# A change to a kernel

A Trainium2 kernel in Tile. Each change is traced through the code before it is run; then its result is given, and at the end why.

## The inputs

From the reference program:

~~~python
D_MODEL = 1024
BATCH = 1
SEQ = 512
DEPTH = 1
CHUNK = 64
N_META = 16
Q_BLOCK = 128
EPS = 1e-6
GLA_HEADS = 4
GLA_DK = 64
GLA_DV = 128
GLA_GATE_RANK = 16
GLA_TAU = 16.0
GLA_QK = GLA_HEADS * GLA_DK
GLA_VW = GLA_HEADS * GLA_DV
MLA_HEADS = 4
MLA_Q_RANK = 256
MLA_KV_RANK = 128
MLA_NOPE = 128
MLA_ROPE = 64
MLA_V = 128
MLA_OUT = MLA_HEADS * MLA_V
ROPE_BASE = 10000.0
D_MIX = GLA_VW + MLA_OUT
IN_WIDTHS = (GLA_QK, GLA_QK, GLA_VW, GLA_VW, GLA_GATE_RANK, MLA_Q_RANK, MLA_KV_RANK, MLA_ROPE)
D_IN = sum(IN_WIDTHS)
N_GROUPS = 8
EXPERTS_PER_GROUP = 8
N_EXPERTS = N_GROUPS * EXPERTS_PER_GROUP
TOP_K = 2
D_EXPERT = 512
MOE_BLOCK = 128
HG_HEADS = 8
HG_DK = 64
HG_DV = 64
HG_WIDTH = HG_HEADS * HG_DK
CONV_WIDTH = 512
CONV_K = 3
N_BRANCH = 2
PEER_HEADS = 8
PEER_NKEYS = 128
PEER_N = PEER_NKEYS * PEER_NKEYS
PEER_QDIM = 256
PEER_HALF = PEER_QDIM // 2
PEER_TOPK = 16
PEER_BLOCK = 128
IN_SPLITS = [HG_WIDTH] * 4 + [CONV_WIDTH] * 3 + [N_BRANCH * D_MODEL]
def setup_inputs(seed=0):
    out = dict(first_inputs(seed))
    for name, value in second_inputs(seed + 1).items():
        if name != "x":
            out[name + "_2"] = value
    return out
def setup_inputs(seed=0):
    import zlib
    import numpy as np
    out = dict(_drawn_inputs(seed))
    spreads = {}
    factors = {'mla_q_norm': 4.65,
     'mla_kv_norm': 3.791,
     'router_group_b': 11.61,
     'router_expert_b': 12.656,
     'hg_lb_logits_2': 4.142,
     'hg_out_norm_g_2': 12.171,
     'norm_final_g_2': 23.859,
     'gla_b_a': 3.236,
     'gla_out_norm': 6.238,
     'ffn_norm': 3.574,
     'norm_ffn_g_2': 10.805}
    for name, (base, spread) in spreads.items():
        noise = np.random.default_rng([zlib.crc32(name.encode()), seed]).standard_normal(out[name].shape)
        drawn = base * np.exp(spread * noise) if base else spread * noise
        out[name] = __import__('jax').numpy.asarray(drawn.astype(out[name].dtype))
    for name, factor in factors.items():
        out[name] = (out[name] * factor).astype(out[name].dtype)
    return out
~~~

## The kernel

This version passes the check below. Parts that the changes do not touch are left out, as marked.

~~~python
# ... lines 1 to 6 stand in the diff
from concourse import mybir
from concourse._compat import with_exitstack
FT = mybir.dt.float32
FR = mybir.dt.float32r
BF = mybir.dt.bfloat16
F16 = mybir.dt.float16
I32 = mybir.dt.int32
U32 = mybir.dt.uint32
I8 = mybir.dt.int8
AF = mybir.ActivationFunctionType
OP = mybir.AluOpType
AX = mybir.AxisListType
PS = bass.MemoryType.PSUM
D = 1024
T = 512
NM = 16
L = T + NM
# ... lines 24 to 37 left out
CONSTS = ["ident", "ones", "chunk_causal", "before", "blk4", "ones64"]
class K:
    pass
def split(k, pool, src, shape, tag, bufs, tags=None):
# ... lines 42 to 45 left out
    nc.scalar.activation(hi, src, AF.Copy)
    nc.vector.tensor_tensor(lo, src, hi.bitcast(FT), op=OP.subtract)
    return hi, lo
def mm3(k, outs, wh, wl, xh, xl, first=True, last=True):
    nc = k.nc
    kc = wh.shape[1]
    for c in range(kc):
        for n, (w, x) in enumerate(((wh, xh), (wh, xl), (wl, xh))):
            for o, s in outs:
                nc.tensor.matmul(o, w[:, c, :], x[:, c, s], start=first and c == 0 and n == 0,
                                 stop=last and c == kc - 1 and n == 2)
def phase_a(k):
    tc, nc, I = k.tc, k.nc, k.I
# ... lines 59 to 61 left out
    with ExitStack() as ctx:
        sb = ctx.enter_context(tc.tile_pool(name="a_sb", bufs=1, reuse_waits="tile"))
        wk = ctx.enter_context(tc.tile_pool(name="a_wk", bufs=2, reuse_waits="tile"))
        pools = ctx.enter_context(ExitStack())
        ps = pools.enter_context(tc.tile_pool(name="a_ps", bufs=2, reuse_waits="tile", space=PS))
        def pm(n=1, parts=128):
            if n == 1:
                t = ps.tile([128, 512], FT, name="mm", tag="mm", bufs=4)
            else:
                t = ps.tile([128, 2, 512], FT, name="uu", tag="uu", bufs=2)
            return t
# ... lines 73 to 91 left out
        for c in range(8):
            g = gain("mix_norm", c)
            nc.scalar.activation(xh[:, c], hT[:, c], AF.Copy, scale=g)
# ... lines 95 to 106 left out
        nc.scalar.activation(r2, pss[:, :, :HL], AF.Sqrt, scale=1.0 / D, bias=k.eps)
# ... lines 108 to 110 left out
        for j in range(5):
            t0 = NM + 128 * j if j < 4 else 0
            nc.tensor.transpose(pc[:, j * 16:j * 16 + 16], rstd[0:16, t0:t0 + 128], k.ident[0:16, 0:16])
# ... lines 114 to 116 left out
        def evac(dst, p, s=None):
            if s is None:
# ... lines 119 to 170 left out
        for c in range(2):
            last = bx(c)[:, :, 63:64]
# ... lines 173 to 178 left out
            nc.vector.tensor_tensor(el[:, X0].rearrange("p (a b) -> p a b", b=64),
                                    last.to_broadcast([128, 8, 64]), bx(c), op=OP.subtract)
# ... lines 181 to 188 left out
        pv = [pm() for _ in range(4)] + [pm(2)[:, 0]]
# ... lines 190 to 197 left out
        for j in range(5):
            pr = 128 if j < 4 else NM
            nc.scalar.activation(vz[:pr, j], pv[j][:pr], AF.Copy, scale=rcol[:pr, j:j + 1])
        def latent(z, n, cols, norm):
# ... lines 202 to 209 left out
            rs = wk.tile([128, L], FT, name="rs", tag="t528", bufs=5)
            if cols == L:
                nc.scalar.activation(rs.rearrange("p (a b) -> p a b", a=2), p[:, :, :HL], AF.Sqrt,
                                     scale=1.0 / n, bias=k.eps)
            else:
                nc.scalar.activation(rs[:, :cols], p[:, 0], AF.Sqrt, scale=1.0 / n, bias=k.eps)
            nc.vector.reciprocal(rs[:, :cols], rs[:, :cols])
            hl = sb.tile([128, 2, kc, cols], FR, name=norm, tag="s5" if kc == 1 else "s8")
            hi, lo = hl[:, 0], hl[:, 1]
            for c in range(kc):
                y = wk.tile([128, L], FT, name="y", tag="t528", bufs=5)[:, :cols]
                nc.vector.scalar_tensor_tensor(y, z[c], gain(norm, c), rs[:, :cols], op0=OP.mult, op1=OP.mult)
                nc.scalar.activation(hi[:, c], y, AF.Copy)
# ... lines 223 to 232 left out
        def turned():
            for j in range(5):
                t0, n = (NM + 128 * j, 128) if j < 4 else (0, NM)
                p = pm()
                for c in range(2):
                    nc.tensor.transpose(p[:n, 128 * c:128 * c + 128], k2[:, c, t0:t0 + n], k.ident)
# ... lines 239 to 254 left out
        def gla(h):
            c, a = h // 2, h % 2
            rows = slice(64 * a, 64 * a + 64)
            p = pm()
            for j in range(4):
                s = slice(128 * j, 128 * j + 128)
                nc.tensor.matmul(p[:, s], ke[rows, c, s], qz[rows, c, s], start=True, stop=True)
# ... lines 262 to 265 left out
            po = pm()
            for j in range(4):
                nc.tensor.matmul(po[:, 128 * j:128 * j + 128], vz[:, j, 128 * h:128 * h + 128], att[:, j],
                                 start=True, stop=False, skip_group_check=True)
                for i in range(2):
                    s = slice(128 * j + 64 * i, 128 * j + 64 * i + 64)
                    nc.tensor.matmul(po[:, s], S[rows, c, 2 * j + i], qz[rows, c, s], start=False, stop=True,
                                     skip_group_check=True)
            sq = wk.tile([128, T], FT, name="sqo", tag="t528", bufs=5)
            nc.scalar.activation(sq, po, AF.Square)
# ... lines 276 to 282 left out
            nc.vector.tensor_tensor(y, y, po, op=OP.mult)
# ... lines 284 to 301 left out
        for j in range(5):
# ... lines 303 to 306 left out
            pr = 128 if j < 4 else NM
            nc.scalar.activation(vm[:pr, j], p[:pr], AF.Copy)
# ... lines 309 to 314 left out
        def mla_in(h):
# ... lines 316 to 318 left out
            nc.scalar.activation(kn[:, h].rearrange("p (a b) -> p a b", a=2), p[:, :, :HL], AF.Copy)
# ... lines 320 to 336 left out
        def gla_split(h):
            nc.scalar.activation(gy[:, 0, h], sr[:, h], AF.Copy)
# ... lines 339 to 343 left out
        def mla_scores(h, j):
            a, c = h % 2, h // 2
            rows = slice(64 * a, 64 * a + 64)
# ... lines 347 to 350 left out
            for n, (i, a0, a1) in enumerate(parts):
                nc.tensor.matmul(p[:, i, :a1 - a0], qn[:, h, q], kn[:, h, a0:a1], start=True, stop=False,
                                 skip_group_check=True)
                nc.tensor.matmul(p[:, i, :a1 - a0], qr[rows, c, q], kr[rows, a0:a1], start=False,
                                 stop=False, skip_group_check=True)
            i, a0, a1 = parts[-1]
            nc.tensor.matmul(p[:, i, a1 - a0 - 64:a1 - a0], mrow, nrow, start=False, stop=True,
                             skip_group_check=True)
# ... lines 359 to 371 left out
        def mla_out(h, j, P, po):
            pt = pm()
            pt2 = pm()
            nc.tensor.transpose(pt2[:NM, 0:128], P[:, 0:NM], k.ident)
            for kt in range(j + 1):
                nc.tensor.transpose(pt[:, 128 * kt:128 * kt + 128], P[:, NM + 128 * kt:NM + 128 * kt + 128], k.ident)
            PT = wk.tile([128, 5, 128], FT, name="PT", tag="PT", bufs=2)
            nc.scalar.activation(PT[:, 0:j + 1], pt[:, 0:128 * (j + 1)].rearrange("p (a b) -> p a b", b=128), AF.Copy)
            nc.vector.tensor_copy(PT[:NM, 4], pt2[:NM, 0:128])
            o = po[:, 128 * j:128 * j + 128]
            e = slice(128 * h, 128 * h + 128)
            for kt in range(j + 1):
                nc.tensor.matmul(o, vm[:, kt, e], PT[:, kt], start=kt == 0, stop=False, skip_group_check=True)
            nc.tensor.matmul(o, vm[:NM, 4, e], PT[:NM, 4], start=False, stop=True, skip_group_check=True)
        wo = [k.load(I["w_out"][i], [128, 2, 1024]) for i in range(2)]
        def gla_out(u):
            o = slice(128 * u, 128 * u + 128)
            wh, wl = (wk.tile([128, 4, 128], FR, name=f"wo{n}", tag=f"w8{n}", bufs=2) for n in "hl")
            for i in range(2):
                c = slice(2 * i, 2 * i + 2)
                nc.scalar.activation(wh[:, c], wo[i][:, :, o], AF.Copy)
# ... lines 393 to 398 left out
        ahead, Ps = 2, {}
        GA, GO = {1: 3}, [2, 4, 6, 8, 10, 12, 14, 16]
        for i in range(len(steps) + ahead):
# ... lines 402 to 408 left out
            if i >= ahead:
                h, j = steps[i - ahead]
                if j == 0:
                    po = ps.tile([128, 512], FT, name="mm", tag="mm", bufs=4)
                mla_out(h, j, Ps.pop(i - ahead), po)
                if j == 3:
                    nc.scalar.activation(Y[:, h], po, AF.Copy)
                if h < 3 and j == 0:
                    mla_in(h + 1)
        pools.close()
        ps8 = ctx.enter_context(tc.tile_pool(name="a_ps8", bufs=1, reuse_waits="tile", space=PS))
        po = [ps8.tile([128, 512], FT, name=f"po{u}") for u in range(8)]
        for c in range(4):
# ... lines 422 to 425 left out
            for u in range(8):
                o = slice(128 * u, 128 * u + 128)
                for n, (a, y) in enumerate(((wh, yh), (wh, yl), (wl, yh))):
                    nc.tensor.matmul(po[u], a[:, o], y, start=c == 0 and n == 0, stop=c == 3 and n == 2)
# ... lines 430 to 435 left out
def col_sums(k, out, xs, t0s=(0, 128, 256, 384)):
# ... lines 437 to 444 left out
    tt, ts = nc.vector.tensor_tensor, nc.vector.tensor_scalar
# ... lines 446 to 448 left out
    tt(t, y, y, op=OP.mult)
    tt(t, t, v, op=OP.mult)
# ... lines 451 to 459 left out
def phase_b(k):
    tc, nc, I = k.tc, k.nc, k.I
# ... lines 462 to 464 left out
    with ExitStack() as ctx:
        sb = ctx.enter_context(tc.tile_pool(name="b_sb", bufs=1, reuse_waits="tile"))
        wk = ctx.enter_context(tc.tile_pool(name="b_wk", bufs=2, reuse_waits="tile"))
        ps = ctx.enter_context(tc.tile_pool(name="b_ps", bufs=1, reuse_waits="tile", space=PS))
        k.ring2 = (ctx.enter_context(tc.tile_pool(name="b_ring", bufs=10, reuse_waits="tile")), 10)
        def pm(tag="m", bufs=2):
            return ps.tile([128, 512], FT, name="p" + tag, tag=tag, bufs=bufs)
# ... lines 472 to 485 left out
        tt, ts, stt = nc.vector.tensor_tensor, nc.vector.tensor_scalar, nc.vector.scalar_tensor_tensor
        act = nc.scalar.activation
        gb = k.vecs[:, VOFF["ffn_norm"]:VOFF["ffn_norm"] + 8, None].to_broadcast([128, 8, 72])
        tt(wr, wr, gb, op=OP.mult)
# ... lines 490 to 505 left out
        def rows(c4):
# ... lines 507 to 531 left out
        tt(t8, gl, bc(col(0), 8), op=OP.is_equal)
# ... lines 533 to 536 left out
        tt(t9, io8, bc(col(1), 8), op=OP.not_equal)
# ... lines 538 to 547 left out
        o1 = sb.tile([128, 4, 64], FT, name="o1")
        o2 = sb.tile([128, 4, 64], FT, name="o2")
# ... lines 550 to 552 left out
        tt(mask, o1, o2, op=OP.add)
# ... lines 554 to 567 left out
        def gather(g, place=place, late=False):
            sg = wk.tile([128, 4, 4, 32], BF, name="sg", bufs=2)
            for j in range(4):
                behind.append(tt(sg[:, j], place[:, j, 4 * g:4 * g + 4, None].to_broadcast([128, 4, 32]), io32,
                                 op=OP.is_equal).ins)
            xs = wk.tile([128, 8, 128], FT, name="xs", bufs=2)
            def part(c4):
                p = pm("x", 2)
                for c in range(4):
                    o = slice(512 * c4 + 128 * c, 512 * c4 + 128 * c + 128)
                    for j in range(4):
                        for n, u in enumerate(u3):
                            nc.tensor.matmul(p[:, 128 * c:128 * c + 128], u[:, j, o], sg[:, j],
                                             start=j == 0 and n == 0, stop=j == 3 and n == 2)
                for c in range(4):
                    act(xs[:, 4 * c4 + c], p[:, 128 * c:128 * c + 128], AF.Copy, scale=gain("ffn_norm", 4 * c4 + c))
            def finish():
                part(1)
                pa = pm("m", 2)
                for j in range(4):
                    nc.tensor.matmul(pa[:, 0:17], sg[:, j], aux[:, j, g], start=j == 0, stop=j == 3)
                ga = wk.tile([128, 4], FT, name="ga", bufs=2)
                t = wk.tile([128, 17], FT, name="gt", bufs=2)
                nc.vector.tensor_copy(t, pa[:, 0:17])
                t3 = t[:, 0:12].rearrange("p (a b) -> p a b", a=3)
                stt(t3, t3, 1.0, k.blk4[:, None, :].to_broadcast([128, 3, 4]), op0=OP.mult, op1=OP.mult,
                    accum_out=ga[:, 0:1])
                tt(ga[:, 2:4], t[:, 12:15:2], t[:, 13:16:2], op=OP.add)
                tt(ga[:, 1:2], ga[:, 3:4], t[:, 16:17], op=OP.add)
                st = flat("st", FR)
                ts(st, io1, ga[:, 2:3], None, op0=OP.is_equal)
                return ga, st
            part(0)
            return xs, finish if late else finish()
        def experts(g, nxt, after=None, which=None, early=()):
            xs, fin = nxt
            pg, pu = pm("g", 1), pm("r", 1)
            for p, n in ((pg, "expert_gate"), (pu, "expert_up")):
                for half in range(2):
                    ws, early = early or [k.load(I[n][4 * g + e, half], [128, 4, 512], which) for e in range(4)], ()
                    for c in range(4):
                        for e in range(4):
                            s = slice(32 * e, 32 * e + 32)
                            nc.tensor.matmul(p[s], xs[:, 4 * half + c, s], ws[e][:, c], start=half == 0 and c == 0,
                                             stop=half == 1 and c == 3, skip_group_check=True)
                    fin = fin() if callable(fin) else fin
            ga, st = fin
            hd = flat("hd")
            act(hd, pg, AF.Silu, scale=ga[:, 1:2])
            stt(hd, pu, ga[:, 1:2], hd, op0=OP.mult, op1=OP.mult)
            nxt = None if after is None else gather(after)
            p = pm("m", 2)
            for f in range(4):
                nc.tensor.transpose(p[:, 128 * f:128 * f + 128], hd[:, 128 * f:128 * f + 128], k.ident)
            ht = flat("ht").rearrange("p (a b) -> p a b", a=4)
            act(ht, p.rearrange("p (a b) -> p a b", a=4), AF.Copy)
            pd = [pm("x", 2) for _ in range(2)]
            for half in range(2):
                ws = [k.load(I["expert_down"][4 * g + e, half], [128, 2, 1024], which) for e in range(4)]
                for f in range(2):
                    for n in range(2):
                        for e in range(4):
                            s = slice(32 * e, 32 * e + 32)
                            nc.tensor.matmul(pd[n][s], ht[:, 2 * half + f, s], ws[e][:, f, 512 * n:512 * n + 512],
                                             start=half == 0 and f == 0, stop=half == 1 and f == 1,
                                             skip_group_check=True)
            yh = wk.tile([128, D], FR, name="yh", bufs=1)
            yl = wk.tile([128, D], FR, name="yl", bufs=1)
            for n in range(2):
                o = slice(512 * n, 512 * n + 512)
                nc.scalar.activation(yh[:, o], pd[n], AF.Copy, scale=ga[:, 0:1])
                stt(yl[:, o], pd[n], ga[:, 0:1], yh[:, o].bitcast(FT), op0=OP.mult, op1=OP.subtract)
# ... lines 640 to 645 left out
        nxt = gather(0, late=True)
        with tc.issue_after(behind[-1]):
            rows(1)
# ... lines 649 to 658 left out
            tt(o1, o1, bc(col(5), 64), op=OP.mult)
            tt(o2, o2, bc(col(6), 64), op=OP.mult)
            tt(o1, o1, o2, op=OP.add)
            rp = sb.tile([128, 3, 4], BF, name="rp")
            rest = sb.tile([128, 4], FT, name="rrest")
            nc.vector.tensor_copy(rp[:, 0], rstd)
            tt(rest, rstd, rp[:, 0], op=OP.subtract)
            nc.vector.tensor_copy(rp[:, 1], rest)
            tt(rp[:, 2], rest, rp[:, 1], op=OP.subtract)
            o1g, o2g = (o.rearrange("p j (g e) -> p j g e", e=4) for o in (o1, o2))
            for j in range(4):
# ... lines 670 to 675 left out
                for n in range(3):
                    nc.gpsimd.tensor_copy(aux[:, j, :, 14 + n:15 + n], rp[:, n, j:j + 1, None].to_broadcast([128, G, 1]))
# ... lines 678 to 686 left out
        _, vals = nc.values_load_multi_w_load_instructions(
# ... lines 688 to 691 left out
        with tc.For_i(0, vals[0], 1):
            ts(rest, rest, -32.0, None, op0=OP.add)
            for g in range(G):
                experts(g, gather(g, rest), which=2)
        experts(G - 1, gather(G - 1), early=early)
    k.ring2 = (None, 0)
LEVELS = (1, 2, 4, 8, 16, 32)
def phase_c(k):
    tc, nc, I = k.tc, k.nc, k.I
    gain = lambda n, c: k.vecs[:, VOFF[n] + c:VOFF[n] + c + 1]
    tt, ts, stt = nc.vector.tensor_tensor, nc.vector.tensor_scalar, nc.vector.scalar_tensor_tensor
    act = nc.scalar.activation
    hx = k.hT[:, :, NM:]
    with ExitStack() as ctx:
        sb = ctx.enter_context(tc.tile_pool(name="c_sb", bufs=1, reuse_waits="tile"))
        wk = ctx.enter_context(tc.tile_pool(name="c_wk", bufs=2, reuse_waits="tile"))
        ps = ctx.enter_context(tc.tile_pool(name="c_ps", bufs=1, reuse_waits="tile", space=PS))
        k.ring2 = (ctx.enter_context(tc.tile_pool(name="c_ring", bufs=2, reuse_waits="tile")), 2)
        hg = ctx.enter_context(ExitStack())
        hp = hg.enter_context(tc.tile_pool(name="c_hg", bufs=2, reuse_waits="tile"))
        def pm(tag="m", bufs=4):
            return ps.tile([128, 512], FT, name="p" + tag, tag=tag, bufs=4)
# ... lines 714 to 716 left out
        gg = sb.tile([128, 2, 8], FT, name="gg")
        g1, g2 = (k.vecs[:, VOFF[n]:VOFF[n] + 8] for n in ("final_norm", "norm_mix_g_2"))
        tt(gg[:, 0], g1, g1, op=OP.mult)
        tt(gg[:, 1], g1, g2, op=OP.mult)
        sums = [pm("h") for _ in range(2)]
        for c in range(8):
            act(xh[:, c], hx[:, c], AF.Copy, scale=gg[:, 1, c:c + 1])
            stt(xl[:, c], hx[:, c], gg[:, 1, c:c + 1], xh[:, c].bitcast(FT), op0=OP.mult, op1=OP.subtract)
# ... lines 725 to 727 left out
            group_sums(k, sums[1], c, sq, gg[:, 0, c:c + 1])
        pt = pm("h")
        for i in range(2):
            t = tmp("sums")
            (act(t, sums[i], AF.Copy) if i else nc.vector.tensor_copy(t, sums[i]))
            group_cols(k, t, pt[:, 4 * i:4 * i + 4])
        rc = sb.tile([128, 3, 4], FT, name="rc")
        ts(rc[:, 0], pt[:, 0:4], 1.0 / D, EPS, op0=OP.mult, op1=OP.add)
# ... lines 736 to 738 left out
        ts(rc[:, 1], rc[:, 1], 1.0 / D, EPS, op0=OP.mult, op1=OP.add)
# ... lines 740 to 743 left out
        act(r12[:, 0], p, AF.Copy)
# ... lines 745 to 779 left out
        pv = [pm() for _ in range(4)]
# ... lines 781 to 789 left out
        for j in range(4):
            act(v[:, j], pv[j], AF.Copy, scale=rc[:, 2, j:j + 1])
# ... lines 792 to 814 left out
        def conv(i):
            p = unit("cc", i)
            a = tmp("cc")
            act(a, p, AF.Copy)
# ... lines 819 to 834 left out
        def hg_core(i, z):
            q, kk, b = z["q"], z["k"], z["b"]
            last = c64(b)[:, :, 63:64]
# ... lines 838 to 840 left out
            tt(c64(k2), last.to_broadcast([128, 8, 64]), c64(b), op=OP.subtract)
# ... lines 842 to 847 left out
            for j in range(4):
                nc.tensor.transpose(p[:, 128 * j:128 * j + 128], k2[:, 128 * j:128 * j + 128], k.ident)
            k2t = hp.tile([128, 4, 128], FT, name="k2t", bufs=1)
            act(k2t, p.rearrange("p (a b) -> p a b", a=4), AF.Copy)
# ... lines 852 to 867 left out
            def scores(n, kx, m, t0, d=None):
                w = lambda t: t.rearrange("p (x y) -> p x y", y=2 * m)[:, :, t0:t0 + m]
                qx = qxs[n % 2]
                for a in range(2):
                    r = slice(64 * a, 64 * a + 64)
                    o = qx[r, a].rearrange("p (x y) -> p x y", y=m)
                    if d is None:
# ... lines 875 to 900 left out
            po = pm("h", 4)
            for j in range(4):
                for a in range(2):
                    nc.tensor.matmul(po[64 * a:64 * a + 64, 128 * j:128 * j + 128],
                                     v[:, j, 128 * i + 64 * a:128 * i + 64 * a + 64], acc[:, 2 * j + a], start=True,
                                     stop=False, skip_group_check=True)
                for c in (2 * j, 2 * j + 1):
                    if c:
                        s = slice(64 * c, 64 * c + 64)
                        nc.tensor.matmul(po[:, s], S[:, c], qe[:, s], start=False, stop=True, skip_group_check=True)
            sq = tmp("sq2")
            act(sq, po, AF.Square, scale=0.125)
            p2 = pm("h", 4)
            nc.tensor.matmul(p2, k.ones64, sq, start=True, stop=True)
            rs = tmp("rs2")
            act(rs, p2, AF.Sqrt, scale=1.0 / 64, bias=k.eps)
            nc.vector.reciprocal(rs, rs)
            stt(rs, po, 0.125, rs, op0=OP.mult, op1=OP.mult)
            stt(ya[:, i], rs, gain("hg_out_norm_g_2", i), z["g"], op0=OP.mult, op1=OP.mult)
# ... lines 920 to 925 left out
        hg.close()
        mp = ctx.enter_context(tc.tile_pool(name="c_mp", bufs=1, reuse_waits="tile"))
        ah, al, bh, bl = (mp.tile([128, 4, T], FR, name=n) for n in ("ah", "al", "bh", "bl"))
        m = mp.tile([128, 8, T], FT, name="m")
        for y, h, l in ((ya, ah, al), (yb, bh, bl)):
            for i in range(4):
                act(h[:, i], y[:, i], AF.Copy)
# ... lines 933 to 942 left out
        for u in range(8 + 1):
            if u < 8:
                gates.append([tmp("ga"), tmp("gb")])
                for t, n in zip(gates[u], ("ga", "gb")):
                    tt(t, unit(n, u), r12[:, 0], op=OP.mult)
                    act(t, t, AF.Sigmoid)
            if u >= 1:
                v = u - 1
                ga, gb = gates[v]
                tt(m[:, v], branch("wa", v, ah, al), ga, op=OP.mult)
# ... lines 953 to 955 left out
        for u in range(8):
            act(mh[:, u], m[:, u], AF.Copy)
# ... lines 958 to 974 left out
        ts(k.rcol[:, 0], pt[:, 0:4], 1.0 / D, EPS, op0=OP.mult, op1=OP.add)
        k.rstd = col_rsqrt(k, sb, k.rcol[:, 0], "rd", k.rcol[:, 1])
    k.ring2 = (None, 0)
def phase_d(k):
    tc, nc, I = k.tc, k.nc, k.I
    gain = lambda n, c: k.vecs[:, VOFF[n] + c:VOFF[n] + c + 1]
    tt, ts, stt = nc.vector.tensor_tensor, nc.vector.tensor_scalar, nc.vector.scalar_tensor_tensor
    act = nc.scalar.activation
    hx = k.hT[:, :, NM:]
    NJ, JG, TB, ND, NS = 128, 4, 32, 256, 2
    NG, N0 = ND // TB, 128 * NS
    JR, JP = 68, 60
    GU = 200
    JL, JA = NJ - JR, JR // 2
    with ExitStack() as ctx:
        dr = ctx.enter_context(tc.tile_pool(name="d_dram", bufs=1, space=bass.MemoryType.DRAM))
        sb = ctx.enter_context(tc.tile_pool(name="d_sb", bufs=1, reuse_waits="tile"))
        pg = ctx.enter_context(tc.tile_pool(name="d_pg", bufs=2, reuse_waits="tile", space=PS))
# ... lines 993 to 1011 stand in the diff
            o = slice(N0 * s, N0 + ND * s)
            for c in range(8):
                y = x[:, c] if s else xs[c // 4][:, c % 4]
                stt(y, hx[:, c, o], gain("norm_ffn_g_2", c), rstd[:, o], op0=OP.mult, op1=OP.mult)
        hdr = dr.tile([128, 8, T], FT, name="hdr")
        nc.scalar.dma_start(hdr, hx)
        k.free_h()
        keys = ep.tile([128, 2048], FT, name="keys", tag="big").rearrange("p (a b) -> p a b", a=16)
        nc.scalar.dma_start(keys, I["peer_keys"])
        def rows_of(j):
            for c4 in range(2):
                p = pm("o", 3)
                for c in range(4):
                    nc.tensor.transpose(p[:, 128 * c:128 * c + 128], xs[c4][:, c, 128 * j:128 * j + 128], k.ident)
                act(ht[j][:, 512 * c4:512 * c4 + 512], p, AF.Copy)
        def top16(vals, src, idx, n):
            nc.vector.max(vals[:, 0:8], src)
            nc.vector.max_index(idx[:, 0:8], vals[:, 0:8], src)
            r = ep.tile([128, 128], FT, name="rep", tag="rep", bufs=2)[:, :n]
            nc.vector.match_replace(r, vals[:, 0:8], src, -3.0e38)
            nc.vector.max(vals[:, 8:16], r)
            nc.vector.max_index(idx[:, 8:16], vals[:, 8:16], r)
        def best(side, h, j, src):
            ix = ep.tile([128, 2, 16], U32, name="ix", bufs=2)
            for i in range(2):
                top16(tv[side][:, j + i, h], src[:, 128 * i:128 * i + 128], ix[:, i], 128)
            nc.vector.tensor_copy(ti[side][:, j:j + 2, h], ix)
        def first(h, s):
            w = k.load(I["peer_wq"][h], [128, 8, 256])
            for side in range(2):
                p = pm()
# ... lines 1043 to 1049 stand in the diff
                    o = slice(128 * j, 128 * j + 128)
                    nc.tensor.matmul(p[:, o], q[:, o], keys[:, 2 * h + side], start=True, stop=True)
                best(side, h, 2 * s, p)
        ia = [sb.tile([128, 128], I32, name=f"ia{j}") for j in range(NS)]
        iat = [sb.tile([128, 128], I32, name=f"iat{j}") for j in range(NS)]
        gg = [sb.tile([128, 128], FT, name=f"gg{j}") for j in range(NS)]
        hk = ep.tile([128, 2, ND], F16, name="hk")
        hg = ep.tile([128, 2, ND], FT, name="hg")
        def second(j):
            top = ep.tile([128, 8, 16], FT, name="top", bufs=2)
            pos = ep.tile([128, 8, 16], U32, name="pos", bufs=2)
            for o, a0, a1, nb in ((0, 0, 4, 16), (64, 4, 16, 4)):
                sh = [128, 8, a1 - a0, nb]
                tt(cand[:, :, o:o + (a1 - a0) * nb].rearrange("p h (a b) -> p h a b", b=nb),
                   tv[0][:, j, :, a0:a1, None].to_broadcast(sh), tv[1][:, j, :, None, 0:nb].to_broadcast(sh), op=OP.add)
            for h in range(8):
                top16(top[:, h], cand[:, h], pos[:, h], 112)
                if h % 3 == 2:
                    yield
            sm = ep.tile([128, 8], FT, name="sm", bufs=2)
            smb = sm[:, :, None].to_broadcast([128, 8, 16])
            nc.vector.tensor_copy(sm, top[:, :, 0])
            tt(top, top, smb, op=OP.subtract)
            act(top, top, AF.Exp)
            nc.vector.tensor_reduce(sm, top, axis=AX.X, op=OP.add)
            nc.vector.reciprocal(sm, sm)
            tt(top, top, smb, op=OP.mult)
            px = ep.tile([128, 4, 128], U32, name="px", bufs=1)
            pf = pos.rearrange("p h k -> p (h k)")
            ts(px[:, 0], pf, 4, None, op0=OP.logical_shift_right)
# ... lines 1080 to 1096 stand in the diff
                tt(eq, eq, tie, op=OP.mult)
                for n in (8, 4, 2):
                    tt(eq[:, 0:n], eq[:, 0:n], eq[:, n:2 * n], op=OP.add)
                tt(res[:, side], eq[:, 0], eq[:, 1], op=OP.add)
                yield
            gt = top.rearrange("p h k -> p (h k)")
            p = pm("o", 3)
            if j < NS:
                nc.vector.tensor_copy(gg[j], gt)
                n = ep.tile([128, 128], FT, name="nn", bufs=1)
                stt(n, res[:, 0], 128.0, res[:, 1], op0=OP.mult, op1=OP.add)
                nc.vector.tensor_copy(ia[j], n)
                nc.tensor.transpose(p[:, 0:128], n, k.ident)
                act(iat[j], p[:, 0:128], AF.Copy)
            else:
                for n, y in enumerate((res[:, 0], res[:, 1], gt)):
                    nc.tensor.transpose(p[:, 128 * n:128 * n + 128], y, k.ident)
                o = slice(128 * (j - NS), 128 * (j - NS) + 128)
                for n in range(2):
                    act(hk[:, n, o], p[:, 128 * n:128 * n + 128], AF.Copy)
                g = ep.tile([128, 128], FT, name="g15", bufs=1)
                act(g, p[:, 256:384], AF.Copy, scale=2.0 ** 15)
                gh = ep.tile([128, 128], F16, name="gh", bufs=1)
                nc.vector.tensor_copy(gh, g)
                nc.vector.tensor_copy(hg[:, 0, o], gh)
                tt(hg[:, 1, o], g, gh, op=OP.subtract)
            yield
        gdr = dr.tile([NG, 128, JL, TB], FT, name="gdr")
        def gates(ge):
            sh = [128, 4, 128]
            iob = io[:, None, :].to_broadcast(sh)
            for tb in range(NG):
                gs = ep.tile([128, 2048], FT, name="gs", tag="big")[:, :JL * TB].rearrange("p (j t) -> p j t", j=JL)
# ... lines 1130 to 1136 stand in the diff
                        for n, o in enumerate((oh, ol)):
                            c = hg[:, n, t0 + i:t0 + i + 1]
                            if n and i % 2:
                                ts(o[:, i], o2[:, i], c, None, op0=OP.mult)
                            else:
                                act(o[:, i], o2[:, i], AF.Copy, scale=c)
                    for i in range(4):
                        for n, o in enumerate((oh, ol)):
                            nc.tensor.matmul(p[:, 128 * i:128 * i + 128], o1[:, i], o[:, i], start=n == 0, stop=n == 1)
                    p3 = p.rearrange("p (t j) -> p t j", t=4)
                    act(gs[:, :, 4 * t4:4 * t4 + 4].rearrange("p j t -> p t j"), p3[:, :, JR:], AF.Copy,
                        scale=2.0 ** -15)
# ... lines 1149 to 1154 left out
        def u_chunk(j, dst):
# ... lines 1156 to 1158 left out
            p = pm() if j < JR + JP else pm("g", 2)
            for c in range(8):
                nc.tensor.matmul(p[:, :ND], w[:, c], x[:, c], start=c == 0, stop=c == 7)
            act(dst, p[:, :ND], AF.Gelu)
        out, rp = {}, []
        def residual(po, j):
            hr = lp.tile([128, 8, 128], FT, name="hr", bufs=1)
            nc.scalar.dma_start(hr, hdr[:, :, 128 * j:128 * j + 128])
            for c in range(8):
                nc.tensor.matmul(po[c // 4][:, 128 * (c % 4):128 * (c % 4) + 128], hr[:, c], k.ident,
                                 start=False, stop=False, skip_group_check=True)
        def gather(rows, idx):
            pool, bufs = rp[0]
            rp.append(rp.pop(0))
            r = pool.tile([128, D], FT, name="rows", bufs=bufs)
            nc.gpsimd.indirect_dma_start(out=r, out_offset=None, in_=rows,
                                         in_offset=bass.IndirectOffsetOnAxis(ap=idx, axis=0))
            return r
        def gathered_u(j):
            dots = sb.tile([128, 128], FT, name=f"dots{j}")
# ... lines 1179 to 1213 stand in the diff
                        for i in range(2):
                            act(y[:, 512 * i:512 * i + 512], po[i], AF.Copy)
                        out[j] = y[:, 0:512], y[:, 512:1024]
                yield
        def pull(g, n):
            for _ in range(n):
                if next(g, 0) == 0:
                    return False
            return True
        def routing():
            for h in range(8):
                first(h, 1)
                yield
            for j in (2, 3):
                yield from second(j)
        for h in range(8):
# ... lines 1230 to 1247 stand in the diff
            if n < JR:
                u_chunk(n, ge[n // JA][:, n % JA])
                if n % 2 == 0:
                    pull(rt, 1)
# ... lines 1252 to 1275 stand in the diff
        ns = [JG * g + j for g in order for j in range(JG)]
        def ahead(i):
            if i >= NJ or ns[i] < JR:
                return
            n, j = ns[i], ns[i] % JG
            if j == 0:
                g = lp.tile([128, NG, JG, TB], FT, name="g4", bufs=2)
                w = lp.tile([128, JG, ND], FT, name="gl", bufs=2)
                gl[n // JG] = w, g
                nc.scalar.dma_start(g, gdr[:, :, n - JR:n - JR + JG].rearrange("b p j t -> p b j t"))
                if n < JR + JP:
                    nc.scalar.dma_start(w, st[:, n - JR:n - JR + JG])
            w, g = gl[n // JG]
            if n >= JR + JP:
# ... lines 1290 to 1296 stand in the diff
                ahead(i)
            for i, n in enumerate(ns):
                ahead(i + AH)
                if i % 2 == 0:
                    vp = k.load(I["peer_v"].rearrange("(a j) d -> a j d", j=NJ)[:, n:n + 2], [128, 2, 1024])
                w = gl[n // JG][0][:, n % JG] if n >= JR else ge[n // JA][:, n % JA]
                for t in range(ND // 128):
                    for c in range(2):
                        nc.tensor.matmul(out[NS + t][c], w[:, 128 * t:128 * t + 128],
                                         vp[:, i % 2, 512 * c:512 * c + 512],
# ... lines 1307 to 1316 stand in the diff
            y = sb.tile([128, D], FT, name="rows", bufs=6)
            ss = lp.tile([128, 4], FT, name="ss", bufs=4)
            h = [slice(512 * i, 512 * i + 512) for i in range(2)]
            for i in range(2):
                act(y[:, h[i]], out[j][i], AF.Square, accum_out=ss[:, i:i + 1])
            tt(ss[:, 2:3], ss[:, 0:1], ss[:, 1:2], op=OP.add)
            act(ss[:, 2:3], ss[:, 2:3], AF.Sqrt, scale=1.0 / D, bias=k.eps)
            nc.vector.reciprocal(ss[:, 3:4], ss[:, 2:3])
            for i, q in enumerate((nc.sync, nc.scalar)):
                stt(y[:, h[i]], out[j][i], ss[:, 3:4], gain_row[:, h[i]], op0=OP.mult, op1=OP.mult)
                q.dma_start(k.out[128 * j:128 * j + 128, h[i]], y[:, h[i]])
@with_exitstack
def body(ctx, tc, I, out):
    nc = tc.nc
    k = K()
    k.tc, k.nc, k.I, k.out = tc, nc, I, out
    cp = ctx.enter_context(tc.tile_pool(name="consts", bufs=1))
    rg = ctx.enter_context(tc.tile_pool(name="ring", bufs=RING))
    k.ring2, k.nload = (None, 0), 0
    def load(src, shape, which=None):
# ... lines 1337 to 1339 left out
        pool = rg if which == 1 or which is None and k.nload % (RING + n2) >= n2 else pool
# ... lines 1341 to 1347 left out
    hp = ctx.enter_context(ExitStack())
    k.free_h = hp.close
    k.hT = hp.enter_context(tc.tile_pool(name="h", bufs=1, side="right", reuse_waits="tile")).tile([128, 8, L], FT, name="hT")
# ... lines 1351 to 1356 left out
    k.ident, k.ones, k.cmask, k.before, blk4, k.ones64 = (cst[:, i] for i in range(len(CONSTS)))
# ... lines 1358 to 1373 left out
def layout(inp):
# ... lines 1375 to 1384 left out
    for n, w in _VECS:
        v = vec[n] if n in vec else g(n).reshape(-1)
        cols.append(v.reshape(w, 128).T)
    A["vecs"] = np.ascontiguousarray(np.concatenate(cols, axis=1))
    idx = np.arange(128)
    con = {"ident": np.eye(128), "ones": np.ones((128, 128)),
# ... lines 1391 to 1409 left out
    nope, ro = wq[:, :, :128], wq[:, :, 128:]
    sw = np.concatenate([ro[:, :, 32:], ro[:, :, :32]], axis=2)
    A["w_qb"] = flat(np.concatenate([nope.reshape(256, 512), ro.reshape(256, 256), sw.reshape(256, 256)], axis=1))
# ... lines 1413 to 1427 left out
    for n, a, b in (("hq", 0, 512), ("hf", 512, 1024), ("hg", 1536, 2048), ("cb", 2048, 2560), ("cc", 2560, 3072),
                    ("ch", 3072, 3584), ("ga", 3584, 4608), ("gb", 4608, 5632)):
# ... lines 1430 to 1439 left out
    A["peer_v"] = np.ascontiguousarray(g("peer_v_2")[0])
    A["final_gain"] = np.ascontiguousarray(np.broadcast_to(g("norm_final_g_2").reshape(1, D), (128, D)))
    A["peer_u_rows"] = np.ascontiguousarray(g("peer_u_2")[0])
    return A
def kernel(**inputs):
    import concourse.bacc as bacc
    from concourse.bass_utils import run_bass_kernel_spmd
    nc = bacc.Bacc("TRN2", target_bir_lowering=False, num_devices=1)
    arrays, I = {}, {}
    for n, a in layout(inputs).items():
        arrays["in_" + n] = a
        I[n] = nc.dram_tensor("in_" + n, a.shape, mybir.dt.from_np(a.dtype), kind="ExternalInput").ap()
    out = nc.dram_tensor("out_0", (T, D), FT, kind="ExternalOutput").ap()
# ... lines 1453 to 1455 left out
    return r.results[0]["out_0"].reshape(1, T, D)
~~~

## The check

Each version is built for the chip and then run in the instruction-level simulator with its race detector on. The run must end, and the outputs must be finite and agree with the reference within bounds. A version can fail by a data race, a semaphore race, a deadlock, NaN or inf, wrong values, a read of memory that it has not written, or a refusal by the build. The simulator fills memory that was never written with NaN and refuses most reads of bytes that still belong to an earlier tile. Tile gives a tile its slot at its first write; tiles of one tag take their slots in the order in which the code first writes them, while other ready work may be reordered; a deadlock over slots is found when the kernel is built. The race detector takes semaphore waits and drains, with what follows from them, as order. Queue order serves between TensorE's matmuls and transposes, except in the row-tile case below; on another engine it does not order a compute instruction's write after an earlier compute instruction's read, whatever the distance. It also counts as data races, when nothing orders them, two engines on one PSUM bank and 32-partition quadrant, reads included; two matmuls from different row tiles of one tiling mode into one bank and quadrant; and two Pool instructions in which different Q7 cores both read or both write the same 16 partitions, the cores being counted from each operand's start partition. A wait on an engine's compute instruction covers its earlier compute instructions. Most reads of SBUF or PSUM bytes last written under another tensor's name are refused, padding included.

## Change 1, to the kernel above

~~~diff
--- before.py
+++ after.py
@@ -1,6 +1,5 @@
 import math
 from contextlib import ExitStack
-from itertools import chain
 import numpy as np
 import concourse.bass as bass
 import concourse.tile as tile
@@ -993,19 +992,21 @@
         early = ctx.enter_context(ExitStack())
         ep = early.enter_context(tc.tile_pool(name="d_ep", bufs=1, reuse_waits="tile"))
         ps = early.enter_context(tc.tile_pool(name="d_ps", bufs=1, reuse_waits="tile", space=PS))
+        ro = ctx.enter_context(ExitStack())
+        pr = ro.enter_context(tc.tile_pool(name="d_pr", bufs=1, reuse_waits="tile", space=PS, side="right"))
         def pm(tag="a", bufs=3):
-            return (pg if tag == "g" else ps).tile([128, 512], FT, name="p" + tag, tag=tag, bufs=bufs)
+            return {"g": pg, "o": pr}.get(tag, ps).tile([128, 512], FT, name="p" + tag, tag=tag, bufs=bufs)
         tv = [ep.tile([128, 4, 8, 16], FT, name=f"tv{i}") for i in range(2)]
         ti = [ep.tile([128, 4, 8, 16], F16, name=f"ti{i}") for i in range(2)]
         ion = ep.tile([128, 16, 128], F16, name="ion")
-        cand = ep.tile([128, 8, 112], FT, name="cand")
+        cand = ep.tile([128, 8, 128], FT, name="cand")[:, :, 0:112]
         nc.gpsimd.iota(ion, pattern=[[1, 16], [0, 128]], base=0, channel_multiplier=0,
                        allow_small_or_imprecise_dtypes=True)
         io = ep.tile([128, 128], F16, name="io")
         nc.gpsimd.iota(io, pattern=[[1, 128]], base=0, channel_multiplier=0, allow_small_or_imprecise_dtypes=True)
         rstd = pm("g", 2)
         col_rows(k, rstd, k.rstd)
-        xs = [ep.tile([128, 4, N0], FT, name="xs", tag="kept", bufs=3) for _ in range(2)]
+        xs = [ep.tile([128, 4, N0], FT, name="xs", tag="kept", bufs=2) for _ in range(2)]
         x = sb.tile([128, 8, ND], FT, name="x")
         ht = [sb.tile([128, D], FT, name=f"ht{j}") for j in range(NS)]
         for s in range(2):
@@ -1043,7 +1044,7 @@
                 for c in range(8):
                     nc.tensor.matmul(p[:, 0:256], w[:, c, 128 * side:128 * side + 128],
                                      x[:, c] if s else xs[c // 4][:, c % 4], start=c == 0, stop=c == 7)
-                q = ep.tile([128, 256], FT, name="q", bufs=3)
+                q = ep.tile([128, 256], FT, name="q", tag="k1", bufs=8)
                 act(q, p[:, 0:256], AF.Copy)
                 p = pm("o", 3)
                 for j in range(2):
@@ -1080,17 +1081,17 @@
             ts(px[:, 1], pf, 15, None, op0=OP.bitwise_and)
             ts(px[:, 2], pf, 2, None, op0=OP.logical_shift_right)
             ts(px[:, 3], pf, 3, None, op0=OP.bitwise_and)
-            pxf = ep.tile([128, 4, 128], F16, name="pxf", bufs=1)
+            pxf = ep.tile([128, 4, 128], F16, name="pxf", tag="k1", bufs=8)
             nc.vector.tensor_copy(pxf, px)
             ts(pxf[:, 2], pxf[:, 2], -12.0, None, op0=OP.add)
             pm64 = ep.tile([128, 128], I8, name="pm64", bufs=1)
             ts(pm64, pxf[:, 0], 3.5, None, op0=OP.is_gt)
             for n in range(2):
                 nc.vector.copy_predicated(pxf[:, n], pm64, pxf[:, 2 + n])
-            res = ep.tile([128, 2, 128], FT, name="res", bufs=2)
+            res = ep.tile([128, 2, 128], FT, name="res", tag="k1", bufs=8)
             yield
             for side in range(2):
-                tie, eq = (ep.tile([128, 16, 128], F16, name=n, tag="kept", bufs=3) for n in ("tie", "eq"))
+                tie, eq = (ep.tile([128, 16, 128], F16, name=n, tag="kept", bufs=2) for n in ("tie", "eq"))
                 act(tie.rearrange("p n (h k) -> p n h k", h=8),
                     ti[side][:, j].rearrange("p h n -> p n h")[:, :, :, None].to_broadcast([128, 16, 8, 16]), AF.Copy)
                 tt(eq, pxf[:, side, None, :].to_broadcast([128, 16, 128]), ion, op=OP.is_equal)
@@ -1130,7 +1131,7 @@
                 for t4 in range(TB // 4):
                     t0 = tb * TB + 4 * t4
                     p = pm("g", 2)
-                    o1, o2, oh, ol = (ep.tile(sh, F16, name=f"o{n}", bufs=2) for n in range(4))
+                    o1, o2, oh, ol = (ep.tile(sh, F16, name=f"o{n}", tag="k1", bufs=8) for n in range(4))
                     for n, o in enumerate((o1, o2)):
                         tt(o, iob, hk[:, n, t0:t0 + 4, None].to_broadcast(sh), op=OP.is_equal)
                     for i in range(4):
@@ -1179,35 +1180,42 @@
             for n in range(128):
                 r = gather(I["peer_u_rows"], ia[j][:, n:n + 1])
                 stt(r, r, 1.0, ht[j], op0=OP.mult, op1=OP.mult, accum_out=dots[:, n:n + 1])
+                if n == 127:
+                    act(dots, dots, AF.Gelu)
+                    tt(gg[j], dots, gg[j], op=OP.mult)
                 yield
-            act(dots, dots, AF.Gelu)
-            tt(gg[j], dots, gg[j], op=OP.mult)
-        def gathered_v(z):
-            rows = {}
-            def fetch(n):
-                if n < 32 * NS:
-                    o = [32 * g + n % 32 for g in range(4)]
-                    rows[n] = [gather(I["peer_v"], iat[n // 32][:, i:i + 1]) for i in o]
-            for n in range(2):
-                fetch(n)
-            for n in range(32 * NS):
-                j, r = n // 32, n % 32
-                fetch(n + 2)
-                if r == 0:
-                    po = [ps.tile([128, 512], FT, name=f"os{i}", tag=f"os{i}") for i in range(2)]
-                    p = pm("g", 2)
-                    nc.tensor.transpose(p[:, 0:128], gg[j], k.ident)
-                    act(z.rearrange("p (g y) -> p g y", g=4)[:, :, 0::33],
-                        p[:, 0:128].rearrange("p (g r) -> p g r", g=4), AF.Copy)
-                rs = rows.pop(n)
+        def z_part(j, r8, pool, tag, bufs):
+            z = pool.tile([128, 4, 8, 32], FT, name="z", tag=tag, bufs=bufs)
+            nc.gpsimd.memset(z, 0.0)
+            p = pm("g", 2)
+            nc.tensor.transpose(p[:, 0:128], gg[j], k.ident)
+            act(z.rearrange("p g r y -> p g (r y)")[:, :, r8:r8 + 232:33],
+                p[:, 0:128].rearrange("p (g r) -> p g r", g=4)[:, :, r8:r8 + 8], AF.Copy)
+            return z
+        def gathered_v(j, zt):
+            rows, z = {}, {}
+            def fetch(r):
+                if r not in rows and r < 32:
+                    rows[r] = [gather(I["peer_v"], iat[j][:, 32 * g + r:32 * g + r + 1]) for g in range(4)]
+            po = [os.tile([128, 512], FT, name=f"os{i}", tag=f"os{i}") for i in range(2)]
+            for r in range(32):
+                for n in range(zt["ahead"] + 1):
+                    fetch(r + n)
+                for r8 in (r - r % 8, r - r % 8 + 8):
+                    if r8 not in z and r8 < 32 and r >= r8 - 4:
+                        z[r8] = z_part(j, r8, *zt["z"](r8))
+                rs, last = rows[r], None
                 for i in range(2):
                     for g in range(4):
-                        o = 1024 * g + 32 * r
-                        nc.tensor.matmul(po[i][32 * g:32 * g + 32], z[:, o:o + 32], rs[g][:, 512 * i:512 * i + 512],
-                                         start=r == 0, stop=r == 31, skip_group_check=True)
-                if r == 0:
+                        m = nc.tensor.matmul(po[i][32 * g:32 * g + 32], z[r - r % 8][:, g, r % 8],
+                                             rs[g][:, 512 * i:512 * i + 512], start=r == 0, stop=False,
+                                             skip_group_check=True)
+                        if last is not None and zt["held"]:
+                            tc.add_manual_dep(m.ins, last.ins.name, mybir.DependencyInfo(
+                                mybir.DependencyClass.NoSync, mybir.DependencyReason.DATA), reason="order")
+                        last = m
+                if r == 31:
                     residual(po, j)
-                if r == 31:
                     out[j] = po
                     if j < NS - 1:
                         y = sb.tile([128, D], FT, name="ht0")
@@ -1230,18 +1238,15 @@
             first(h, 0)
             if h < NS:
                 rows_of(h)
-        rp.append((sb, 6))
+        rp.append((sb, 9))
         gp = ctx.enter_context(tc.tile_pool(name="d_ge", bufs=1, reuse_waits="tile", side="right"))
         ge = [gp.tile([128, n, ND], FT, name=f"ge{i}") for i, n in enumerate((JA, JR - JA))]
-        rt, ga = routing(), chain(*(gathered_u(j) for j in range(NS)))
+        zt = {"ahead": 1, "held": True, "z": lambda r8: (ep, ("ion", "cand")[r8 // 8 % 2], 1)}
+        rt, ga, gv = routing(), [gathered_u(j) for j in range(NS)], [gathered_v(j, zt) for j in range(NS)]
         for j in range(NS):
             for _ in second(j):
                 pass
-            pull(ga, 3)
-        taken = [0]
-        def some(n):
-            taken[0] += n
-            pull(ga, n)
+            pull(ga[0], 3)
         st = dr.tile([128, JP, ND], FT, name="st")
         gt, kept = gates(ge), None
         for n in range(JR + JP):
@@ -1252,24 +1257,28 @@
             else:
                 i = (n - JR) % JG
                 if i == 0:
-                    while pull(rt, 1):
-                        pass
-                    kept = ep.tile([128, JG, ND], FT, name="kept", bufs=3)
+                    if n == JR:
+                        while pull(rt, 1):
+                            pass
+                        ro.close()
+                        os = ctx.enter_context(tc.tile_pool(name="d_os", bufs=1, reuse_waits="tile", space=PS,
+                                                            side="right"))
+                    kept = ep.tile([128, JG, ND], FT, name="kept", bufs=2)
                 u_chunk(n, kept[:, i])
                 if i == JG - 1:
                     nc.scalar.dma_start(st[:, n - JR - i:n - JR + 1], kept)
                 pull(gt, 1)
-            pull(ga, (n + 1) * GU // (JR + JP) - n * GU // (JR + JP))
+            if not pull(ga[0], (n + 1) * GU // (JR + JP) - n * GU // (JR + JP)) and n % 2:
+                pull(gv[0], 1)
         while pull(gt, 1):
             pass
         early.close()
         lp = ctx.enter_context(tc.tile_pool(name="d_lp", bufs=2, reuse_waits="tile"))
         ps = ctx.enter_context(tc.tile_pool(name="d_po", bufs=1, reuse_waits="tile", space=PS))
-        rp.append((lp, 6))
+        rp[:] = [(sb, 9)] * 9 + [(lp, 5)] * 5
+        zt.update(ahead=2, held=False, z=lambda r8: (lp, "z", 2))
         for j in range(NS, 4):
             out[j] = [ps.tile([128, 512], FT, name=f"o{j}{i}") for i in range(2)]
-        z = lp.tile([128, 4096], FT, name="z", bufs=1)
-        nc.gpsimd.memset(z, 0.0)
         gl = {}
         nd, nl = (JR + JP) // JG, (JL - JP) // JG
         order = sorted(range(NJ // JG), key=lambda g: (g - nd + 0.6) / nl if g >= nd else (g + 0.5) / nd)
@@ -1290,7 +1299,6 @@
                 u_chunk(n, w[:, j])
             b = w[:, j].rearrange("p (b t) -> p b t", t=TB)
             tt(b, b, g[:, :, j], op=OP.mult)
-        rows_left = gathered_v(z)
         AH = 3
         with tc.manual_schedule(engines={mybir.EngineType.PE}):
             for i in range(AH):
@@ -1307,10 +1315,14 @@
                                          start=i == 0, stop=i == NJ - 1, skip_group_check=True)
                     if i == 0:
                         residual(out[NS + t], NS + t)
-                if i < NJ // 2 - 4:
-                    pull(ga, 1)
                 if i % 2:
-                    pull(rows_left, 1)
+                    pull(gv[0], 1)
+                pull(ga[1], 1 if i < 16 else 2)
+                if i >= 72:
+                    pull(gv[1], (i - 71) * 32 // 56 - (i - 72) * 32 // 56)
+            for g in gv:
+                while pull(g, 1):
+                    pass
         gain_row = sb.tile([128, D], FT, name="ht1")
         nc.scalar.dma_start(gain_row, I["final_gain"])
         for j in range(4):
~~~

### Trace

1. The hunks in diff order:
- `chain` import goes.
- PSUM pool `d_pr` (right side) takes tag "o"; `cand` is padded to 128 columns; tag "kept" drops from 3 to 2 buffers.
- `q`, `pxf`, `res` and the four one-hot tiles of `gates` share tag "k1", `bufs=8`.
- `gathered_u` runs Gelu and the gate product inside trip 127.
- `gathered_v` becomes one generator per j. Its z tiles come from `z_part`, its PSUM from `os`, and it has manual edges and the residual at r == 31.
- "rows" in `sb` goes from 6 to 9 buffers; `zt` is added, with z in `ep` tags "ion" and "cand".
- `ro.close()` and `d_os` come at n == JR; `gv[0]` is pulled in the chunk loop.
- After `early.close()`, `rp` holds 9 sb and 5 lp entries, and `zt` switches to `lp`.
- In the PE-scheduled loop, pulls of `ga[1]`, `gv[0]` and `gv[1]` change.

2. PSUM banks. Before JR: "g" 2, "a" 3, "o" 3, which is 8. After `ro.close()`: "g" 2, "a" 3, os0 and os1, which is 7. After `early.close()`: "g" 2, four `o{j}{i}`, two os, which is 8. Can `pm("o")` be called after `ro.close()`? Its users are `rows_of`, `first` and `second`, and `while pull(rt, 1)` drains the last of them first. Closed.

3. z indexing. The slice `r8:r8 + 232:33` gives offsets r8 + 33i for i = 0..7. For r8 = 24 the last is 24 + 231 = 255, inside 256. Row i, column r8 + i is the column of token 32g + r8 + i, and the source slice `r8:r8 + 8` has 8 entries. The memset covers the other elements. Pool writes SBUF and ScalarE reads PSUM, both legal. Values close.

4. Accumulation. `start=r == 0` opens each of four quadrants of a bank; these are column tiles with a full 128-row contraction, so there is no row-tile conflict. `residual` at r == 31 adds with `start=False` over columns whose bits r == 0 set. No matmul carries stop any more: the Trainium skill says of PSUM that the last flag has no observable effect. Closed.

5. "k1" sizes in bytes per partition: `q` 256·4 = 1024, `pxf` 4·128·2 = 1024, `res` 2·128·4 = 1024, one-hots 4·128·2 = 1024. Eight slots cover two groups of four one-hots. `pxf` and `res` live through one `second`, with `first` interleaved at most by whole generators (routing runs all `first` before `second`). `gates` starts after routing is drained. Closed. For "kept" with two slots, `tie` and `eq` of one side fit; `xs` has two tiles, last read in `first(h, 0)` and `rows_of`, before `second`. Closed.

6. When does `gv[0]` start? `ga[0]` has 128 yields. Two `pull(ga[0], 3)` take 6, leaving 122. The chunk loop's cumulative count is (n+1)·200//128: at n = 77 it is 78·200//128 = 121, at n = 78 it is 123. So n = 78 takes the 122nd yield and then meets the end; n is even, so no gv pull. At n = 79 the pull fails and n % 2 is 1: the first `pull(gv[0], 1)`. Here n ≥ 68, so `os` exists, and gg[0] received its product in trip 127. Closed.

7. How far does `gv[0]` go before `early.close()`? Odd n from 79 to 127 gives (127 − 79)/2 + 1 = 25 pulls, so r = 0..24. z tiles by trip: r = 0 makes z[0] (tag "ion"); r = 4 makes z[8] ("cand"); r = 12 makes z[16] ("ion", z[0] last read at r = 7); r = 20 satisfies `r >= r8 - 4` and makes z[24] in "cand" (z[8] last read at r = 15). Slots: z is 4·8·32·4 = 4096, `ion` 16·128·2 = 4096, `cand` 8·128·4 = 4096. The old contents were last read in `second`, drained at n == JR. Inside the loop this closes.

8. What of r = 25..31? `early.close()` closes `ep`. Then the `z=lambda r8: (lp, "z", 2)` in `zt.update(...)` changes only later `z_part` calls. `if r8 not in z` is false for 24, so r = 25..31 still read `z[24]`, a tile of the closed `ep`. They are traced at i = 1, 3, ..., 13 of the PE loop. So `lp` opens over memory whose tile has seven trips of readers to come.

9. Does an early `lp` tile cover those bytes? Taken in the order of the `tile` calls, `ep` has tv 2·2048 and ti 2·1024, ending at 6144; ion to 10240; cand 10240–14336. In `lp`, `ahead` returns at once while `ns[i] < JR` (order is 0, 1, 2, ...), so hr comes first at i = 0 (0–4096), then rows, 5·4096: lp0 4096–8192, lp1 8192–12288, lp2 12288–16384. lp1 and lp2 overlap z[24]. The placement is inferred from call order, but `lp` totals about 48 KiB from the same base, so some early `lp` tile over cand is likely.

10. Who fills lp1 and lp2? `rp` starts with nine sb entries. At i = 0 `ga[1]` takes sb 1. At i = 1, r = 25 with `ahead` 2 fetches r = 26 and 27, sb 2–9, then `ga[1]` takes lp0. At i = 2 `ga[1]` takes lp1. At i = 3, r = 26 fetches r = 28 into lp2, lp3, lp4 and sb.
The matmuls of r = 28 read lp2. A tile's release depends on all its accessors, and z[24]'s accessors run to r = 31. With `reuse_waits="tile"`, the gather into lp2 waits for z[24]'s release, hence for the r = 31 matmuls. These stand behind r = 28 in PE's manual order, and r = 28 waits for lp2. That is a cycle.

11. If the release instead came at the pool close, the gather would overwrite z[24] while r = 26 onward still reads it, giving foreign bytes; a builder refusing the use of a closed pool's tile would be another ending. The release's dependence on all accessors favours the cycle.

12. Remaining places. The `held` edges chain matmuls of one trip in code order if the second argument is the predecessor; the added edges are NoSync and the same engine orders them. `y = sb.tile(..., name="rows", bufs=6)` stands beside `bufs=9` in the gathers; what a mismatch does is not shown. `gv[1]` starts at i = 73 (2·32//56 = 1). `ga[1]` needs 128 − 0 yields: 16 by i = 15, then 2 per trip, done by i = 71 (16 + 112 = 128), so gg[1] is ready before z_part(1, ...). `gv[0]` ends at i = 13, before os is taken again. Closed.

13. The weightiest finding is z[24] outliving `ep`: seven trips read a tile of a closed pool while row buffers that those trips need are placed over it. The cycle through lp2 would be met when slots are allocated, ahead of any run. Weaker alternatives are a refusal at the build or a read of foreign bytes; a placement that spares cand's bytes until i = 13 would let it pass. The forecast is a deadlock.

Verdict before the run: it deadlocks (chance of passing: 27 in 100).

### Result

The version was refused by the build.

~~~text
AssertionError: In a pool, same tags must have the same bufs, align_bytes and offset, but bufs 6 != 9 or align_bytes 32 != 32 or offset None != None for rows
  line 1466, in kernel: body(tc, I, out)
  line 1377, in body: phase_d(k)
  line 1329, in phase_d: y = sb.tile([128, D], FT, name="rows", bufs=6)
~~~

## Trying a fix

Step 12 named this fault: the final tile of tag "rows" in `sb` asks for `bufs=6`, while the gathers asked for 9, which the message reports at line 1329. The repair has to give it 9; lowering `rp` would undo the change.

~~~diff
--- before.py
+++ after.py
@@ -1327,5 +1327,5 @@
         nc.scalar.dma_start(gain_row, I["final_gain"])
         for j in range(4):
-            y = sb.tile([128, D], FT, name="rows", bufs=6)
+            y = sb.tile([128, D], FT, name="rows", bufs=9)
             ss = lp.tile([128, 4], FT, name="ss", bufs=4)
             h = [slice(512 * i, 512 * i + 512) for i in range(2)]
~~~

Both users of "rows" in `sb` now ask for 9 buffers, and the gathers had already set that total, so no space is added. The refusal came while the last tiles were being traced, before slots were allocated. The hidden risk is z[24]: it lies in the closed pool `ep` and is read up to r = 31, while row buffers of `lp` may wait for its release. A deadlock there is about as likely as a pass. Chance of passing: 45 in 100.

The patched version deadlocked.

~~~text
DeadlockException: Deadlock detected!
Tile ht1_23698 (needed by I-23699, InstDMACopy from kernel.py::1327) is waiting for a slot of tag 'ht1' (without tag= or offset=, a tile's tag is its name) of pool 'd_sb' (bufs=1); all of that tag's slots are held by ht1_15505.
Tile w_21522 (needed by I-21523, InstDMACopy from kernel.py::1357) is waiting for a slot of tag 'w' (without tag= or offset=, a tile's tag is its name) of pool 'ring' (bufs=4); all of that tag's slots are held by w_21309, w_21390, w_21434, w_21478.
Tile rows_21365 (needed by I-21368, InstDMACopy from kernel.py::1175) is waiting for a slot of tag 'rows' (without tag= or offset=, a tile's tag is its name) of pool 'd_sb' (bufs=9); all of that tag's slots are held by rows_21166, rows_21170, rows_21174, rows_21178, rows_21345, rows_21349, rows_21353, rows_21357, rows_21361.
[cut]
~~~

### A second try, on top of the first

The run shows the first fault gone: the refusal over "rows" no longer appears, and a deadlock that it hid now shows. The message is cut, so the tile at the root is not named. `rows_21365` finds nine holders in `d_sb`, four of them likely the rows of r = 25. All four `ring` slots are held too, the oldest likely `vp` of i = 0, so TensorE is stuck at i = 0 or 1. There `residual` needs `hr` from `lp`, laid over the closed `ep`. The one `ep` tile with readers left is z[24], made at r = 20 in "cand" and read to r = 31. An `lp` tile over it waits for matmuls placed behind its own reader. One cure is to let z[24] live in a pool that stays open. "ht0" of `sb` has the same 4096 bytes and is idle between `gathered_u(0)` and `y`.

~~~diff
--- before.py
+++ after.py
@@ -1242,5 +1242,6 @@
         gp = ctx.enter_context(tc.tile_pool(name="d_ge", bufs=1, reuse_waits="tile", side="right"))
         ge = [gp.tile([128, n, ND], FT, name=f"ge{i}") for i, n in enumerate((JA, JR - JA))]
-        zt = {"ahead": 1, "held": True, "z": lambda r8: (ep, ("ion", "cand")[r8 // 8 % 2], 1)}
+        zt = {"ahead": 1, "held": True,
+              "z": lambda r8: (sb, "ht0", 1) if r8 == 24 else (ep, ("ion", "cand")[r8 // 8 % 2], 1)}
         rt, ga, gv = routing(), [gathered_u(j) for j in range(NS)], [gathered_v(j, zt) for j in range(NS)]
         for j in range(NS):
~~~

The last z tile in `ep` is now z[16], read up to r = 23, before `early.close()`, so no tile in `lp` waits for the PE loop. In "ht0" the order is `ht[0]`, z[24], then `y` at r = 31 after the last matmul on z[24]; no space is added. In tag "rows" a fetch two trips ahead waits only for rows gathered earlier. The risk is another holder in the cut part of the message, or a fault past the scheduler such as a race. Chance of passing: 77 in 100.

The patched version passed the check.

The two patches together cure both faults for the check; nothing was run on a chip. The first alone ended in the deadlock. The second gives up no part of the change: z[24] takes idle "ht0" memory. The passing run supports z[24] as what held the cycle, but the printed part of the deadlock message names no tile of `ep`. A tile of `lp` can still wait for an earlier tile of its own tag that is read in the PE loop; the second try's "no tile in `lp` waits for the PE loop" holds only of waits on tiles left by `ep`. The path through `hr` is inferred and rests partly on left-out lines and on the placement of tiles. Moving the last trips of `gathered_v(0)` ahead of `early.close()` would need another home for `residual`'s `hr`.

## Why change 1 failed

The builder's rule, given by the first message, is that all tiles of one tag in one pool must ask for the same `bufs`, `align_bytes` and `offset`, of which only `bufs` differed here; a tag left out is taken from `name`. Before the change `rp.append((sb, 6))` met a 6 in the output loop.

The second fault, hidden by the first, has another rule. Where a pool with `reuse_waits="tile"` lies on the bytes of a closed pool, each of its tiles waits for the last use of the earlier tiles on its bytes. Closing a pool does not end the use of a tile that later code still reads. Such a tile must not have its last use behind an instruction that needs the memory laid over it. Before the change `z` was made in `lp`, after `early.close()`, and `gathered_v` ran only in the PE loop, so none of its tiles outlived `ep`. The passing run with z[24] in `sb` bears this out, though not which `lp` tile waited first.

On a chip. The build refuses this version, so no program exists and nothing reaches a chip.

The trace in hindsight. Step 12 had the line that decided the first result in hand. It noted that `y = sb.tile(..., name="rows", bufs=6)` "stands beside `bufs=9`" and closed with "what a mismatch does is not shown". The printed code held a strong hint: the diff itself edits each "kept" tile to 2 and each "k1" tile to 8 together.

Steps 8 to 10 made z[24] the main finding, and the runs bore out the forecast deadlock as the second fault. The exact cycle of step 10, through lp2, was not confirmed. The full `ring` points to a stall of TensorE before r = 28, and the placement in step 9 stayed inferred. If TensorE was waiting for `hr`, then `hr` lay over z[24], and step 9's place for it, 0–4096, clear of `cand`, was false.

Step 5's "closed" on "kept" leaves out the `kept` chunks that share those two slots; these start after routing is drained.

To carry over. When a change alters the buffer count of a tag, search the same pool for every other tile of that tag, including those whose tag comes only from `name`, and compare the counts. When a change lets a generator run across the close of a pool, list the tiles that it still reads afterwards and check that no instruction which must come before their last use needs the memory laid over them. Keeping such a tile in a pool that stays open is one way to ensure this.
